# A change to a kernel

A Trainium2 kernel in raw Bass. Each change is traced through the code before it is run; then its result is given, and at the end why.

## The inputs

From the reference program:

~~~python
D_MODEL = 2048
BATCH = 1
SEQ = 512
DEPTH = 1
CTX_LEN = 256
GRID_W = 64
W_CONV = 1024
CONV_K = 3
SSM_H = 16
SSM_P = 64
W_SSM = 1024
SSM_G = W_SSM // SSM_H
W_FFT = 1024
FFT_GROUPS = 4
FFT_GW = W_FFT // FFT_GROUPS
N_BRANCH = 3
RMS_EPS = 1e-6
U_OFF = 4 * W_CONV
IN_WIDTH = 4 * W_CONV + 2 * W_SSM + 2 * W_FFT + N_BRANCH * D_MODEL
kernel_name = "hybrid_conv_s5_fnet_parallel_dit_block"
_drawn_inputs = setup_inputs
def setup_inputs(seed: int = 0) -> dict:
    key = jax.random.key(seed)
    ks = jax.random.split(key, 26)
    f32 = jnp.float32
    nrm = lambda k, shape, std: jax.random.normal(k, shape, f32) * std
    inp = {}
    inp['x'] = nrm(ks[0], (BATCH, SEQ, D_MODEL), 1.0)
    inp['c'] = nrm(ks[1], (BATCH, D_MODEL), 1.0)
    inp['ctx'] = nrm(ks[2], (BATCH, CTX_LEN, D_MODEL), 1.0)
    inp['c_ctx'] = nrm(ks[3], (D_MODEL,), 1.0)
    inp['w_ada'] = nrm(ks[4], (DEPTH, D_MODEL, 3 * D_MODEL), 0.5 * D_MODEL ** -0.5)
    inp['b_ada'] = nrm(ks[5], (DEPTH, 3 * D_MODEL), 0.01)
    inp['g_pre'] = 1.0 + nrm(ks[6], (DEPTH, D_MODEL), 0.02)
    inp['g_post'] = 1.0 + nrm(ks[7], (DEPTH, D_MODEL), 0.02)
    inp['w_in'] = nrm(ks[8], (DEPTH, D_MODEL, IN_WIDTH), D_MODEL ** -0.5)
    inp['conv_w'] = nrm(ks[9], (DEPTH, CONV_K, W_CONV), CONV_K ** -0.5)
    inp['ssm_lam_re'] = -0.5 + nrm(ks[10], (DEPTH, 2, SSM_G, SSM_P), 0.01)
    inp['ssm_lam_im'] = (math.pi * jnp.arange(SSM_P, dtype=f32)
                         + nrm(ks[11], (DEPTH, 2, SSM_G, SSM_P), 0.01))
    inp['ssm_log_dt'] = jax.random.uniform(ks[12], (DEPTH, 2, SSM_G), f32,
                                           minval=math.log(1e-3), maxval=math.log(1e-1))
    inp['ssm_b_re'] = nrm(ks[13], (DEPTH, 2, SSM_G, SSM_P, SSM_H), (2 * SSM_H) ** -0.5)
    inp['ssm_b_im'] = nrm(ks[14], (DEPTH, 2, SSM_G, SSM_P, SSM_H), (2 * SSM_H) ** -0.5)
    inp['ssm_c_re'] = nrm(ks[15], (DEPTH, 2, SSM_G, SSM_H, SSM_P), SSM_P ** -0.5)
    inp['ssm_c_im'] = nrm(ks[16], (DEPTH, 2, SSM_G, SSM_H, SSM_P), SSM_P ** -0.5)
    inp['ssm_d'] = nrm(ks[17], (DEPTH, W_SSM), 1.0)
    inp['glu_wa'] = nrm(ks[18], (DEPTH, W_SSM, W_SSM), W_SSM ** -0.5)
    inp['glu_wb'] = nrm(ks[19], (DEPTH, W_SSM, W_SSM), W_SSM ** -0.5)
    inp['fourier_w'] = nrm(ks[20], (DEPTH, W_FFT, W_FFT), W_FFT ** -0.5)
    inp['proj_a'] = nrm(ks[21], (DEPTH, W_CONV, D_MODEL), W_CONV ** -0.5)
    inp['proj_b'] = nrm(ks[22], (DEPTH, W_SSM, D_MODEL), W_SSM ** -0.5)
    inp['proj_c'] = nrm(ks[23], (DEPTH, W_FFT, D_MODEL), W_FFT ** -0.5)
    inp['w_out'] = nrm(ks[24], (DEPTH, D_MODEL, D_MODEL), D_MODEL ** -0.5)
    return inp
def setup_inputs(seed=0):
    import zlib
    import numpy as np
    out = dict(_drawn_inputs(seed))
    spreads = {}
    factors = {'ctx': 64.0,
     'c_ctx': 64.0,
     'b_ada': 4.727,
     'g_pre': 5.057,
     'g_post': 67.201,
     'ssm_lam_re': 64.0,
     'ssm_lam_im': 37.824,
     'ssm_log_dt': 44.936,
     'ssm_b_re': 55.168,
     'ssm_b_im': 54.864,
     'ssm_c_re': 54.632,
     'ssm_c_im': 52.896,
     'ssm_d': 4.103,
     'glu_wa': 3.598,
     'glu_wb': 5.848,
     'proj_b': 3.57,
     'fourier_w': 2.997,
     'proj_c': 2.998}
    for name, (base, spread) in spreads.items():
        noise = np.random.default_rng([zlib.crc32(name.encode()), seed]).standard_normal(out[name].shape)
        drawn = base * np.exp(spread * noise) if base else spread * noise
        out[name] = __import__('jax').numpy.asarray(drawn.astype(out[name].dtype))
    for name, factor in factors.items():
        out[name] = (out[name] * factor).astype(out[name].dtype)
    return out
~~~

## The kernel

This version passes the check below. Parts that the changes do not touch are left out, as marked.

~~~python
import math
import numpy as np
# ... lines 3 to 8 stand in the diff
D = 2048
T = 512
TC = 256
GRID = 64
W = 1024
H, P, G = 16, 64, 64
FG, FGW = 4, 256
EPS = 1e-6
KD, KW = D // 128, W // 128
TT, CT = T // 128, TC // 128
L = 8
NC, NX = TC // L, T // L
NQ = NC + NX
GB = 128 // H
NB = G // GB
# ... lines 24 to 29 stand in the diff
    def __init__(self, eng, sem):
        self.eng, self.sem, self.n, self.added = eng, sem, 0, 0
    def add(self, ins):
        ins.then_inc(self.sem, 1)
# ... lines 34 to 38 left out
    def link(self, ins):
        self.add(ins)
        self.wait()
def repeat(eng, n, body, counts=(), peel=0):
    starts = [c.n for c, _ in counts]
    if ROLLED:
        for i in range(peel):
            body(i)
        with eng.Fori(peel, n) as i:
            for (c, per), s in zip(counts, starts):
                c.n = i * per + s
                before = c.added
            body(i)
            assert all(c.added - before == per for c, per in counts)
        for (c, per), s in zip(counts, starts):
            c.n = s + n * per
    else:
        for i in range(n):
            body(i)
            for (c, per), s in zip(counts, starts):
                assert c.n == s + (i + 1) * per, (c.n, s, i, per)
ROLLED = True
def sl(i, size):
    return bass.ds(i * size, size)
def program(nc, x, c, ctx, c_ctx, w_ada, b_ada, g_pre, g_post, w_in, conv_w, lam_re, lam_im, log_dt,
            b_re, b_im, c_re, c_im, ssm_d, glu_wa, glu_wb, fourier_w, proj_a, proj_b, proj_c, w_out,
            dft_w, dft_t, out):
    w_ada, w_in, conv_w = w_ada[0], w_in[0], conv_w[0]
# ... lines 67 to 70 left out
    def at(name, shape, off, dt=F32):
        n = int(np.prod(shape[1:])) * 4
        assert off + n <= top, (name, off, n, top)
        return nc.alloc_sbuf_tensor_at(name, shape, dt, offset=off)
    class Region:
        def __init__(self, start):
            self.p = start
        def __call__(self, name, shape, dt=F32):
            t = at(name, shape, self.p, dt)
            self.p += int(np.prod(shape[1:])) * 4
            self.p = (self.p + 31) // 32 * 32
            return t
    keep = Region(base[0])
    ident = keep("ident", [128, 128])
    vecs = keep("vecs", [128, V_END])
    cs = keep("cs", [128, KD, 2])
    small = keep("small", [128, 64])
# ... lines 88 to 98 stand in the diff
    C1 = r("C1", [128, 128, H])
# ... lines 100 to 105 stand in the diff
    start_at = r.p
    r = Region(block_at)
    V = r("V", [128, 2, GB, L * H])
# ... lines 109 to 111 left out
    Z = at("Z", [128, 2, 2, PB, NQ], r.p - 2 * GB * 128 * 4)
# ... lines 113 to 117 left out
    S = r("S", [128, 2, 2, PB, NQ])
    PH = r("PH", [128, 2, 2, PB, NQ])
# ... lines 120 to 132 left out
    lam = r("lam", [128, 2, P])
    ldt = r("ldt", [128, 1])
    ZN = r("ZN", [128, 7, 2, P])
# ... lines 136 to 174 stand in the diff
    def sem(name):
        sems[name] = nc.alloc_semaphore(name)
        return sems[name]
    vec_in, x_in, ssm_in, b_in, ada_used = map(sem, ["vec_in", "x_in", "ssm_in", "b_in", "ada_used"])
    ada_in = [sem(f"ada_in{i}") for i in range(4)]
    w_in_s = [sem(f"w_in{i}") for i in range(NSLOT)]
    w_used = sem("w_used")
    dve_s, act_s, pool_s = map(sem, ["dve_steps", "act_steps", "pool_steps"])
    id_done, vec_ps, vec_cp, sg_done, cs_done = map(sem, ["id_done", "vec_ps", "vec_cp", "sg_done", "cs_done"])
    ada_ps, row_cp, col_ps, col_cp = map(sem, ["ada_ps", "row_cp", "col_ps", "col_cp"])
    zn_done, p0_ps, p0_cp, brw_done = map(sem, ["zn_done", "p0_ps", "p0_cp", "brw_done"])
    pw_tab, bb_done, var_done, rt_done, rs_done, y2_done = map(sem, "pw_tab bb_done var_done rt_done rs_done y2_done".split())
    y_done, h_ps, h_done = map(sem, ["y_done", "h_ps", "h_done"])
    ac_done = sem("ac_done")
    ac_free = [sem(f"ac_free{i}") for i in range(4)]
    (u_cur, ut_ps, ut_cp, u_ps, u_cp, v_done, vt_ps, vt_cp, s_ps, s_cp, k_ps, t_cp, t_add, cp_done, m_in,
# ... lines 191 to 202 stand in the diff
    ph_conv = (NB, lambda i: [q for k in ("xa", "ca", "ba", "za") for q in win(COL[k], (i, 1, 0))])
    def ph_merge(branch, mat):
        return (KD // 4, lambda i: [q for j in range(4) for q in
                                    win(COL["gl"] + branch * D, (i, 4, j)) + [(mat, 0, 0, (i, 4, j))]])
# ... lines 207 to 211 left out
    stream = [ph_u, ph_conv, ph_merge(0, proj_a), ph_glu, ph_merge(1, proj_b), ph_f, ph_fw, ph_merge(2, proj_c)]
    U0, A0 = [0], [0]
    ACCS = (4, 4, 8, 12, 8, 4, 8, 8)
    for (n, units), accs in zip(stream, ACCS):
        U0.append(U0[-1] + n * len(units(0)))
        A0.append(A0[-1] + n * accs)
    MIX = FG
# ... lines 219 to 224 stand in the diff
    def _(sp):
        for rr, src in ((V_BADA, b_ada[0:1, 0:2 * D]), (V_GPRE, g_pre[0:1, :]), (V_CONV, conv_w),
                        (V_SSMD, ssm_d[0:1, :]), (V_C, c[0:1, :]), (V_CC, c_ctx.rearrange("(a n) -> a n", a=1))):
            n = src.shape[0] * src.shape[1] // 128
            sp.dma_start(vrow[rr:rr + n, :], src.rearrange("a (r p) -> (a r) p", p=128)).then_inc(vec_in, 16)
        for i, src in enumerate((lam_re, lam_im)):
            sp.dma_start(lam[:, i, :], src[0].rearrange("d g p -> (d g) p")).then_inc(ssm_in, 16)
        sp.dma_start(ldt[:, :], log_dt[0].rearrange("d (g a) -> (d g) a", a=1)).then_inc(ssm_in, 16)
        for i, src in enumerate((b_re, b_im)):
            sp.dma_start(braw[:, i, :], src[0].rearrange("d g p h -> (d g) (p h)")).then_inc(b_in, 16)
        for i, src in enumerate((c_re, c_im)):
            sp.dma_start(craw[:, :, i, :], src[0].rearrange("d g h p -> (d g) h p")).then_inc(b_in, 16)
        def ada_unit(n):
            q, k = n // 4, n % 4
            col = D + q * 512 if q < 4 else (q - 4) * 512
# ... lines 240 to 245 left out
        for t in range(TT):
            sp.dma_start(xn[:, t, :], x[0, t * 128:(t + 1) * 128, :]).then_inc(x_in, 16)
        for t in range(CT):
# ... lines 249 to 254 stand in the diff
                for j, (mat, row, col, (ii, m, jj)) in enumerate(units(i)):
                    u = i * per + (U0[k] + j)
                    s = (U0[k] + j) % NSLOT
                    cc = (ii * m + jj) * 128 + col
                    if not isinstance(cc, int):
                        sp.compute_val(cc * 4)
                    if not isinstance(u, int) or u >= NSLOT:
                        sp.wait_ge(w_used, u - (NSLOT - 1))
                    cc = (ii * m + jj) * 128 + col
# ... lines 264 to 277 stand in the diff
                sp.wait_ge(w_used, u - (NSLOT - 1))
# ... lines 279 to 287 stand in the diff
            sp.wait_ge(o_done, t + 1)
            sp.dma_start(out[0, t * 128:(t + 1) * 128, :], Og[:, t, :]).then_inc(out_s, 16)
        sp.wait_ge(out_s, 16 * TT)
    @blk.gpsimd
# ... lines 292 to 297 stand in the diff
        pool.wait_ge(pw_tab, 6)
        pool.wait_ge(h_done, KD)
        def phases_of(b):
            pool.wait_ge(x_done, b) if not (isinstance(b, int) and b == 0) else None
            re, im = (PH[:, ri].rearrange("p d l q -> p (d l) q") for ri in range(2))
            n, lev = 1, 0
            while n < NQ:
                m = min(n, NQ - n)
                pr, pi = (w[:, lev, sl(b, 8)].unsqueeze(2).to_broadcast([128, 8, m]) for w in (PWr, PWi))
# ... lines 307 to 315 left out
                if n < NQ:
                    st.link(last)
            last.then_inc(ph_done, 1)
# ... lines 319 to 341 stand in the diff
        pe.wait_ge(id_done, 1)
        pe.wait_ge(vec_in, 96)
        tr(ss[:, 0, 0:V_END], vrow[:, :], ident[0:V_END, 0:V_END]).then_inc(vec_ps, 1)
# ... lines 345 to 385 left out
        for k in range(KD):
# ... lines 387 to 389 left out
            for t in range(TT):
                tr(ss[:, b, t * 128:(t + 1) * 128], xn[:, t, k * 128:(k + 1) * 128], ident[:, :])
# ... lines 392 to 414 stand in the diff
                    n = i * 4 + a
                    if a >= 4 or not isinstance(n, int) or n >= 4:
                        pe.wait_ge(ac_free[a], i)
                for v in range(2):
                    s = 2 * j + v
                    pe.wait_ge(w_in_s[s], i * 16 + 16)
# ... lines 421 to 427 left out
        def conv_turn(b):
# ... lines 429 to 472 left out
            last.then_inc(y_ps, 1)
            pe.wait_ge(yt_cp, 1)
            pe.wait_ge(yt_cp, b + 1)
            for i in range(L):
# ... lines 477 to 503 stand in the diff
        pe.wait_ge(dft_in, 32)
        for gr in range(FG):
            for t in range(TT):
                if gr:
# ... lines 508 to 514 stand in the diff
            for wt in range(2):
                n = 2 * gr + wt
                pe.wait_ge(ac_free[n % 2], A0[6] // 4 + n // 2)
                for t in range(TT):
                    for a in range(2):
                        last = mm(ac[:, n % 2, :], pp[:, t, a * 256 + wt * 128:a * 256 + (wt + 1) * 128],
                                  dftt[:, a, t, :], start=(t == 0 and a == 0), stop=(t == 3 and a == 1))
# ... lines 522 to 580 stand in the diff
        a = nc.scalar.activation
        cp = lambda o, i, scale=1.0: nc.scalar.activation(o, i, ACT.Copy, scale=scale)
# ... lines 583 to 627 left out
        def conv_turn(b):
            first = isinstance(b, int) and b == 0
# ... lines 630 to 657 left out
            for d in range(2):
                act.wait_ge(s_ps, 2 * b + (d + 1))
                for q in range(2):
                    for ri in range(2):
                        for s in range(2):
                            src = ss[64 * ri:64 * ri + 64, 2 * d + q, 0:4 * NQ].rearrange(
# ... lines 664 to 686 left out
            act.wait_ge(w_used, b * 8 + (U0[1] + 8))
            if not first:
                act.wait_ge(a_done, b)
            a(sg[:, :], ac[:, 3, :], ACT.Sigmoid).then_inc(sig_done, 1)
            act.wait_ge(y_ps, b + 1)
            for q in range(2):
                last = cp(yt[:, :, 64 * q:64 * q + 64].rearrange("c i (g h) -> c g i h", g=4),
# ... lines 694 to 733 stand in the diff
                if gr:
                    act.wait_ge(pw_done, 2 * gr)
# ... lines 736 to 753 stand in the diff
                else:
# ... lines 755 to 761 stand in the diff
    @blk.vector
    def _(dve):
        st = Count(dve, dve_s)
        v = nc.vector
        tt, ts_, stt, cpy = v.tensor_tensor, v.tensor_scalar, v.scalar_tensor_tensor, v.tensor_copy
        link = st.link
# ... lines 768 to 841 left out
        for _ in range(3):
# ... lines 843 to 861 left out
        col = lambda n: ss[:, n // 4, (n % 4) * 128:(n % 4 + 1) * 128]
# ... lines 863 to 917 left out
        def powers(dst, A, e0, n, rev, b, d, T1, T2, tmp):
# ... lines 919 to 921 left out
            br, bi = (A_[:, es, cols].rearrange("p e g -> p g e").unsqueeze(3).to_broadcast(shape) for A_ in A)
# ... lines 923 to 928 left out
        def conv_turn(b):
# ... lines 930 to 968 left out
            sr, si, pr, pi, zr, zi = (f(q[:, ri]) for q in (S, PH, Z) for ri in range(2))
# ... lines 970 to 1016 left out
            dve.wait_ge(yT_ps, b + 1)
            uo = uT[:, bass.ds(b * (TC + T) + TC, T)].rearrange("p (c i) -> p c i", i=L)
            stt(uo, uo, vecs[:, bass.ds(b + V_SSMD, 1)], ss[:, 2, :].rearrange("p (i c) -> p c i", i=L),
                ALU.mult, ALU.add).then_inc(y_pre, 1)
        st.add(cpy(vcv[:, :].rearrange("p (b k) -> p k b", k=3),
                   vecs[:, V_CONV:V_CONV + 24].rearrange("p (k b) -> p k b", k=3)))
        st.wait()
# ... lines 1024 to 1038 stand in the diff
                    o = mT[:, bass.ds(i * (4 * T) + j * T, T)]
                    freed(dve, k, i, 2 * j)
                    dve.wait_ge(w_used, i * 12 + (U0[k] + 3 * j + 3))
                    free = ac_free[(2 * j + 1) % 4]
                    if br and (j or not isinstance(i, int) or i):
# ... lines 1044 to 1053 stand in the diff
        def glu_turn(i):
            for j in range(4):
                za, wa, wb = ((3 * j + q) % 4 for q in range(3))
                dve.wait_ge(gl_sig, i * 4 + (j + 1))
                dve.wait_ge(w_used, i * 16 + (U0[3] + 4 * j + 4))
                tt(gtm2[:, :], ac[:, za, :], gsig[:, :], ALU.mult).then_inc(ac_free[za], 1)
                freed(dve, 3, i, 3 * j + 2)
# ... lines 1061 to 1072 stand in the diff
                dve.wait_ge(zc_sig, i * 4 + (j + 1))
# ... lines 1074 to 1083 stand in the diff
        cpy(GG[:, :], flat).then_inc(gg_done, 1)
        dve.wait_ge(gg_done, 1)
        dve.wait_ge(gpr_ps, 1)
        tt(GG[:, :], GG[:, :], flat, ALU.mult).then_inc(gg_done, 1)
        dve.wait_ge(gg_done, 2)
        for cb in range(4):
# ... lines 1090 to 1103 stand in the diff
    block.__exit__(None, None, None)
CONV_STEPS = 9
NAMES = ['x', 'c', 'ctx', 'c_ctx', 'w_ada', 'b_ada', 'g_pre', 'g_post', 'w_in', 'conv_w', 'ssm_lam_re',
# ... lines 1107 to 1126 left out
        args.append(nc.dram_tensor(name, a.shape, mybir.dt.from_np(a.dtype), kind="ExternalInput").ap())
# ... lines 1128 to 1131 left out
~~~

## The check

Each version is built for the chip and then run in the instruction-level simulator with its race detector on. The run must end, and the outputs must be finite and agree with the reference within bounds. A version can fail by a data race, a semaphore race, a deadlock, NaN or inf, wrong values, a read of memory that it has not written, or a refusal by the build. The simulator fills memory that was never written with NaN and refuses most reads of bytes that still belong to an earlier tile.

## Change 1, to the kernel above

~~~diff
--- before.py
+++ after.py
@@ -3,6 +3,7 @@
 import concourse.bass as bass
 from concourse import mybir
 F32 = mybir.dt.float32
+F32R = mybir.dt.float32r
 I32 = mybir.dt.int32
 ALU = mybir.AluOpType
 ACT = mybir.ActivationFunctionType
@@ -24,6 +25,7 @@
 PB = GB // 2
 COL = dict(xa=0, ba=W, ca=2 * W, za=3 * W, u=4 * W, zb=5 * W, f=6 * W, zc=7 * W, gl=8 * W)
 NSLOT = 4
+GC = 256
 UNIT = 8
 V_BADA, V_GPRE, V_CONV, V_SSMD, V_C, V_CC, V_END = 0, 32, 48, 72, 80, 96, 112
 class Count:
@@ -88,11 +90,12 @@
     ones = keep("ones", [128, 128])
     vmod = keep("vmod", [128, 2, KD, 2])
     vcv = keep("vcv", [128, 24])
+    wslot_at = keep.p
     wslot = keep("wslot", [128, NSLOT, UNIT * 128])
+    hx_at = keep.p
     hx = keep("hx", [128, KD, T])
     scan_at = keep.p
     r = Region(scan_at)
-    uT = r("uT", [128, NB * (TC + T)])
     Ar = r("Ar", [128, L + 1, 128])
     Ai = r("Ai", [128, L + 1, 128])
     B1 = r("B1", [128, 128, H])
@@ -100,6 +103,9 @@
     PWr = r("PWr", [128, 7, 64])
     PWi = r("PWi", [128, 7, 64])
     R8 = r("R8", [128, 64])
+    u_at = r.p
+    uT = r("uT", [128, NB * (TC + T)])
+    abr_at = r.p
     Abr = r("Abr", [128, KW * T])
     block_at = r.p
     hc = r("hc", [128, KD, TC])
@@ -136,39 +142,52 @@
     q2 = r("q2", [128, 2, 128])
     zt = [r(f"zt{i}", [128, P]) for i in range(8)]
     ei = r("ei", [128, P], I32)
-    r = Region(scan_at)
+    r = Region(u_at)
     cn = r("cn", [128, CT, D])
     braw = r("braw", [128, 2, P * H])
-    rows = at("rows", [2, 2 * D], block_at - KW * T * 4)
+    rows = at("rows", [2, 2 * D], abr_at)
     r = Region(scan_at - KD * T * 4)
     craw = r("craw", [128, H, 2, P])
     Braw = r("Braw", [128, 128, H])
     Brw2 = r("Brw2", [128, 128, H])
     tq = r("tq", [128, 128, H])
-    abr_at = block_at - KW * T * 4
-    b2nd = at("b2nd", [128, KW * T], scan_at + NB * (TC + T) * 4)
-    gacc = at("gacc", [128, D], scan_at + (NB * (TC + T) + KW * T) * 4)
-    gwt1_at = abr_at + D * 4
-    gwt = [at(f"gwt{i}", [128, D], abr_at + i * D * 4) for i in range(2)]
-    r = Region(block_at)
-    mT = r("mT", [128, KD * T])
-    bact = r("bact", [128, KW * T])
+    wlo = at("wlo", [128, NSLOT, UNIT * 128], wslot_at, F32R)
+    hxh = at("hxh", [128, KD, T], hx_at, F32R)
+    r = Region(scan_at)
+    whi = r("whi", [128, 2, UNIT * 128], F32R)
+    hit = at("hit", [128, 4, T], r.p, F32R)
     gsig = r("gsig", [128, T])
     gtm1 = r("gtm1", [128, T])
     gtm2 = r("gtm2", [128, T])
-    dftt = r("dftt", [128, 2, TT, T])
-    gprod = r("gprod", [128, D])
-    r = Region(scan_at)
-    pp = r("pp", [128, TT, 512])
+    gt = r("gt", [128, T])
     dftw = r("dftw", [128, 2, 512])
-    r = Region(scan_at)
-    Og = r("Og", [128, TT, D])
+    b2_at = u_at - KW * T * 4 // 2
+    assert r.p <= b2_at
+    b2nd = at("b2nd", [128, KW, 2, T], b2_at, F32R)
+    mlo = at("mlo", [128, KD, T], b2_at, F32R)
+    bah = at("bah", [128, KW, T], abr_at, F32R)
+    fT = at("fT", [128, KW * T], abr_at)
+    r = Region(block_at)
+    bal_at = r.p
+    bal = r("bal", [128, KW, T], F32R)
+    dftt = at("dftt", [128, 2, TT, T], bal_at)
+    mT_at = r.p
+    mT = r("mT", [128, KD * T])
+    mhi = at("mhi", [128, KD, T], mT_at, F32R)
+    hxl_at = r.p
+    hxl = r("hxl", [128, KD, T], F32R)
+    pp = at("pp", [128, TT, 512], r.p)
+    gwt = r("gwt", [128, 4, GC])
+    gacc = r("gacc", [128, GC])
+    ssq = at("ssq", [128, 16], hxl_at + (KD + TT) * T * 4)
+    xr = at("xr", [128, TT, D], hx_at)
+    Og = at("Og", [128, TT, D], hxl_at)
+    r = Region(abr_at)
     GG = r("GG", [128, D])
-    sqj = at("sqj", [128, 512], abr_at)
-    ssq = at("ssq", [128, 16], abr_at + 2048)
-    grow = at("grow", [1, D], block_at + (KD * T + KW * T + 3 * T + 2 * TT * T) * 4)
-    baro = at("baro", [1, D], gwt1_at)
-    xr = at("xr", [128, TT, D], block_at + KD * T * 4)
+    gpart = r("gpart", [128, D])
+    grow = r("grow", [1, D])
+    baro = r("baro", [1, D])
+    gate_dram = nc.dram_tensor("gate_dram", (128, D), F32, kind="Internal").ap()
     ss = nc.alloc_psum_tensor("ss", [128, 4, 512], F32)
     ac = nc.alloc_psum_tensor("ac", [128, 4, 512], F32)
     sems = {}
@@ -191,12 +210,14 @@
      x_done, y_ps, yt_cp, yT_ps, y_pre, ph_done, xa_cp, sig_done, bc2) = map(sem, (
         "u_cur ut_ps ut_cp u_ps u_cp v_done vt_ps vt_cp s_ps s_cp k_ps t_cp t_add cp_done m_in "
         "x_done y_ps yt_cp yT_ps y_pre ph_done xa_cp sig_done bc2").split())
+    w_hi, w_lo, hit_done, hl_done, hs_done, b2_done, ba_done, ml_done, o_free, gate_used, gate_out = map(
+        sem, "w_hi w_lo hit_done hl_done hs_done b2_done ba_done ml_done o_free gate_used gate_out".split())
     a_done, gs_done, m_done, ge_in, ge_th, ge_done = map(sem, "a_done gs_done m_done ge_in ge_th ge_done".split())
     gl_sig, gl_done, pw_done, f_cp, p_cp, p_ps, f2_cp, dft_in, zc_sig, zc_done = map(
         sem, "gl_sig gl_done pw_done f_cp p_cp p_ps f2_cp dft_in zc_sig zc_done".split())
-    gw_in = [sem(f"gw_in{i}") for i in range(2)]
-    gw_used, gacc_done, gb_ps, gg_done, gp_in, o_cp, sq_done, o_done, xr_in, out_s, gpr_ps = map(
-        sem, "gw_used gacc_done gb_ps gg_done gp_in o_cp sq_done o_done xr_in out_s gpr_ps".split())
+    gw_in = [sem(f"gw_in{i}") for i in range(4)]
+    gb_ps, gg_done, gp_in, o_cp, sq_done, o_done, xr_in, out_s, gpr_ps = map(
+        sem, "gb_ps gg_done gp_in o_cp sq_done o_done xr_in out_s gpr_ps".split())
     win = lambda col, n: [(w_in, 0, col, n), (w_in, 1024, col, n)]
     phases = []
     ph_u = (KW // 2, lambda i: [q for j in range(2) for q in win(COL["u"], (i, 2, j))])
@@ -219,6 +240,10 @@
     def freed(eng, k, i, a):
         eng.wait_ge(ac_free[a % 4], i * (ACCS[k] // 4) + ((A0[k] + a) // 4 + 1
                                                          + (MIX if k >= 6 and a % 4 < 2 else 0)))
+    def unit(k, i, j):
+        per = len(stream[k][1](0)) if k < 8 else 8
+        return i * per + (U0[k] + j), (U0[k] + j) % NSLOT, \
+            i * (per * 16 // NSLOT) + ((U0[k] + j) // NSLOT + 1) * 16
     block = nc.Block()
     blk = block.__enter__()
     @blk.sync
@@ -249,6 +274,24 @@
             sp.dma_start(cn[:, t, :], ctx[0, t * 128:(t + 1) * 128, :]).then_inc(x_in, 16)
         for n in range(4, 32):
             ada_unit(n)
+        def gate_loads(br, i, j):
+            if j == 0 and (br or not isinstance(i, int)):
+                col = i * GC + (br * 4 - 1) * GC
+                if not isinstance(col, int):
+                    sp.compute_val(col * 4)
+                sp.wait_ge(gate_used, i * KD + br * 4 * KD)
+                sp.dma_start(gate_dram[:, bass.ds(i * GC + (br * 4 - 1) * GC, GC)], gacc[:, :]).then_inc(gate_out, 16)
+            if j == 0 and br == 0 and isinstance(i, int):
+                sp.wait_ge(a_done, NB)
+                sp.wait_ge(y_pre, NB)
+            for r in range(4 * j, 4 * j + 4):
+                if not isinstance(i, int):
+                    sp.compute_val((i * GC + (2 * D + br * 4 * GC)) * 4)
+                if br or not isinstance(i, int) or r > 3:
+                    sp.wait_ge(gate_used, i * KD + (br * 4 * KD + r - 3))
+                sp.dma_start(gwt[:, r % 4, :],
+                             w_ada[r * 128:(r + 1) * 128, bass.ds(i * GC + (2 * D + br * 4 * GC), GC)])\
+                    .then_inc(gw_in[r % 4], 16)
         for k, (turns, units) in enumerate(stream):
             per = len(units(0))
             def body(i):
@@ -264,14 +307,16 @@
                     sp.dma_start(wslot[:, s, :].rearrange("p (k c) -> p k c", k=UNIT),
                                  mat[row:row + 1024, bass.ds(cc, 128)]
                                  .rearrange("(k p) c -> p k c", p=128)).then_inc(w_in_s[s], 16)
-            repeat(sp, turns, body, peel=(1 if k == 0 else 0))
+                    if k in (2, 4) and j % 3 == 2:
+                        gate_loads(k // 2 - 1, i, j // 3)
+            repeat(sp, turns, body, peel=(1 if k in (0, 2) else 0))
             if k == 4:
-                sp.wait_ge(ge_done, 8)
+                sp.wait_ge(gate_used, D // GC * KD)
+                sp.dma_start(gate_dram[:, D - GC:D], gacc[:, :]).then_inc(gate_out, 16)
+            if k == 5:
+                sp.wait_ge(w_used, U0[5])
                 sp.dma_start(dftw[:, :, :], dft_w.rearrange("(k p) c -> p k c", p=128)).then_inc(dft_in, 16)
                 sp.dma_start(dftt[:, :, :, :], dft_t.rearrange("a (k p) c -> p a k c", p=128)).then_inc(dft_in, 16)
-        sp.wait_ge(gacc_done, 1)
-        sp.dma_start(grow[0:1, :], g_post[0:1, :]).then_inc(gp_in, 16)
-        sp.dma_start(baro[0:1, :], b_ada[0:1, 2 * D:3 * D]).then_inc(gp_in, 16)
         for cb in range(4):
             for j in range(8):
                 u = U0[-1] + cb * 8 + j
@@ -279,9 +324,13 @@
                 sp.dma_start(wslot[:, u % NSLOT, :].rearrange("p (k c) -> p k c", k=2),
                              w_out[j * 256:(j + 1) * 256, cb * 512:(cb + 1) * 512]
                              .rearrange("(k p) c -> p k c", p=128)).then_inc(w_in_s[u % NSLOT], 16)
-            if cb == 0:
-                sp.wait_ge(m_done, 32)
-                sp.wait_ge(gg_done, 2)
+                if cb == 0 and j == 3:
+                    sp.wait_ge(w_used, U0[-1])
+                    sp.wait_ge(gate_out, 16 * (D // GC))
+                    sp.dma_start(grow[0:1, :], g_post[0:1, :]).then_inc(gp_in, 16)
+                    sp.dma_start(baro[0:1, :], b_ada[0:1, 2 * D:3 * D]).then_inc(gp_in, 16)
+                    sp.dma_start(gpart[:, :], gate_dram[:, :]).then_inc(gp_in, 16)
+            if cb == 1:
                 for t in range(TT):
                     sp.dma_start(xr[:, t, :], x[0, t * 128:(t + 1) * 128, :]).then_inc(xr_in, 16)
         for t in range(TT):
@@ -292,6 +341,7 @@
     def _(pool):
         st = Count(pool, pool_s)
         g = nc.gpsimd
+        g.memset(ones[:, :], 1.0)
         st.link(g.memset(ident[:, :], 0.0))
         g.affine_select(out=ident[:, :], in_=ident[:, :], compare_op=ALU.not_equal, fill=1.0, base=0,
                         pattern=[[-1, 128]], channel_multiplier=1).then_inc(id_done, 1)
@@ -319,23 +369,43 @@
         g.memset(PH[:, 0, :, :, 0:1].rearrange("p d l q -> p (d l) q"), 1.0)
         st.link(g.memset(PH[:, 1, :, :, 0:1].rearrange("p d l q -> p (d l) q"), 0.0))
         repeat(pool, NB, phases_of, [(st, 13)])
-        for t in (5, 7):
-            freed(pool, 2, 3, t)
-        def load(k):
-            pool.dma_start(gwt[k % 2][:, :], w_ada[k * 128:(k + 1) * 128, 2 * D:3 * D]).then_inc(gw_in[k % 2], 16)
-        load(0)
-        load(1)
-        for k in range(KD):
-            pool.wait_ge(gw_in[k % 2], 16 * (k // 2 + 1))
-            if k == 0:
-                st.link(g.tensor_scalar(gacc[:, :], gwt[0][:, :], cs[:, 0, 0:1], 0.0, ALU.mult, ALU.add))
+        def lo(k, i, j):
+            u, s, _ = unit(k, i, j)
+            pool.wait_ge(w_hi, u - (U0[2] - 1))
+            g.tensor_tensor(wlo[:, s, :], wslot[:, s, :], whi[:, (U0[k] + j) % 2, :].bitcast(F32), ALU.subtract)\
+                .then_inc(w_lo, 1)
+        def gate_tile(br, i, r):
+            n = i * KD + (br * 4 * KD + r)
+            pool.wait_ge(gw_in[r % 4], i * 64 + (br * 256 + r // 4 * 16 + 16))
+            scale = cs[:, r, 0:1].to_broadcast([128, GC])
+            if r == 0:
+                if br or not isinstance(i, int):
+                    pool.wait_ge(gate_out, i * 16 + br * 64)
+                g.tensor_tensor(gacc[:, :], gwt[:, 0, :], scale, ALU.mult).then_inc(gate_used, 1)
             else:
-                st.link(g.tensor_scalar(gprod[:, :], gwt[k % 2][:, :], cs[:, k, 0:1], 0.0, ALU.mult, ALU.add))
-            if k + 2 < KD:
-                load(k + 2)
-            if k:
-                st.link(g.tensor_tensor(gacc[:, :], gacc[:, :], gprod[:, :], ALU.add))
-        g.memset(ones[:, :], 1.0).then_inc(gacc_done, 1)
+                st.link(g.tensor_tensor(gwt[:, r % 4, :], gwt[:, r % 4, :], scale, ALU.mult))
+                pool.wait_ge(gate_used, n)
+                g.tensor_tensor(gacc[:, :], gacc[:, :], gwt[:, r % 4, :], ALU.add).then_inc(gate_used, 1)
+        def merge_turn(k):
+            def body(i):
+                for j in range(4):
+                    lo(k, i, 3 * j)
+                    lo(k, i, 3 * j + 1)
+                    for r in (0, 1):
+                        gate_tile(k // 2 - 1, i, 4 * j + r)
+                    lo(k, i, 3 * j + 2)
+                    for r in (2, 3):
+                        gate_tile(k // 2 - 1, i, 4 * j + r)
+            return body
+        pool.wait_ge(y_pre, NB)
+        pool.wait_ge(a_done, NB)
+        for k in range(2, 9):
+            turns = stream[k][0] if k < 8 else 4
+            per = len(stream[k][1](0)) if k < 8 else 8
+            if k in (2, 4):
+                repeat(pool, turns, merge_turn(k), [(st, KD - 1)], peel=(1 if k == 2 else 0))
+            else:
+                repeat(pool, turns, lambda i: [lo(k, i, j) for j in range(per)])
     @blk.tensor
     def _(pe):
         mm, tr = nc.tensor.matmul, nc.tensor.transpose
@@ -392,23 +462,39 @@
             for t in range(CT):
                 last = tr(ss[:, b + 1, t * 128:(t + 1) * 128], cn[:, t, k * 128:(k + 1) * 128], ident[:, :])
             last.then_inc(h_ps, 1)
-        def product(k, i, j, nu, a, rhs, wait_free=True):
-            per, accs = len(stream[k][1](0)), (4, 4, 8, 12, 8, 4, 8, 8)[k]
+        def product(k, i, j, nu, a, rhs, ready=None):
             bank = a % 4
-            n = i * accs + (A0[k] + a)
-            if A0[k] + a >= 4 or not isinstance(n, int) or n >= 4:
-                pe.wait_ge(ac_free[bank], (n - bank) // 4 if isinstance(n, int)
-                           else i * (accs // 4) + (A0[k] + a - bank) // 4)
+            mix = MIX if k >= 6 and bank < 2 else 0
+            if A0[k] + a >= 4 or not isinstance(i, int) or i:
+                pe.wait_ge(ac_free[bank], i * (ACCS[k] // 4) + ((A0[k] + a) // 4 + mix))
             for v in range(nu):
-                u = i * per + (U0[k] + j + v)
-                s = (U0[k] + j + v) % NSLOT
-                pe.wait_ge(w_in_s[s], i * (per * 16 // NSLOT) + ((U0[k] + j + v) // NSLOT + 1) * 16)
+                u, s, arrived = unit(k, i, j + v)
+                h = (U0[k] + j + v) % 2
+                ends = lambda q: dict(start=(v == 0 and q == 0), stop=(v == nu - 1 and q == UNIT - 1))
+                if k < 2:
+                    pe.wait_ge(w_in_s[s], arrived)
+                    for q in range(UNIT):
+                        last = mm(ac[:, bank, :], wslot[:, s, q * 128:(q + 1) * 128], rhs(v * UNIT + q), **ends(q))
+                    last.then_inc(w_used, 1)
+                    continue
+                pe.wait_ge(w_hi, u - (U0[2] - 1))
                 for q in range(UNIT):
-                    last = mm(ac[:, bank, :], wslot[:, s, q * 128:(q + 1) * 128], rhs(v * UNIT + q),
-                              start=(v == 0 and q == 0), stop=(v == nu - 1 and q == UNIT - 1))
+                    if ready:
+                        ready(v * UNIT + q)
+                    w = whi[:, h, q * 128:(q + 1) * 128]
+                    xh, xl = rhs(v * UNIT + q)
+                    mm(ac[:, bank, :], w, xh, start=(v == 0 and q == 0), stop=False)
+                    mm(ac[:, bank, :], w, xl, start=False, stop=False)
+                pe.wait_ge(w_lo, u - (U0[2] - 1))
+                for q in range(UNIT):
+                    last = mm(ac[:, bank, :], wlo[:, s, q * 128:(q + 1) * 128], rhs(v * UNIT + q)[0],
+                              start=False, stop=(v == nu - 1 and q == UNIT - 1))
                 last.then_inc(w_used, 1)
         pe.wait_ge(h_done, KD)
         x_of = lambda q: hx[:, q, :]
+        xs_of = lambda q: (hxh[:, q, :], hxl[:, q, :])
+        ba_of = lambda q: (bah[:, q, :], bal[:, q, :])
+        b2_of = lambda q: (b2nd[:, q, 0, :], b2nd[:, q, 1, :])
         def u_turn(i):
             for j in range(2):
                 for a in (2 * j, 2 * j + 1):
@@ -477,27 +563,29 @@
                 last = tr(ss[:, 2, i * NX:(i + 1) * NX], yt[:, i, :], ident[0:NX, 0:NX])
             last.then_inc(yT_ps, 1)
         repeat(pe, NB, conv_turn)
-        def merge(k, branch, ready):
+        def merge(k, ready, peel=0):
             def body(i):
+                first = isinstance(i, int) and i == 0
                 for j in range(4):
-                    product(k, i, 3 * j, 2, 2 * j, x_of)
-                    if j == 0 and isinstance(i, int) and i == 0 or (j == 0 and not isinstance(i, int)):
+                    product(k, i, 3 * j, 2, 2 * j, xs_of,
+                            (lambda q: pe.wait_ge(hs_done, q + 1)) if k == 2 and first and j == 0 else None)
+                    if j == 0:
                         pe.wait_ge(*ready)
-                    product(k, i, 3 * j + 2, 1, 2 * j + 1, lambda q: branch[:, q * T:(q + 1) * T])
-            repeat(pe, KD // 4, body)
-        merge(2, Abr, (a_done, NB))
+                    product(k, i, 3 * j + 2, 1, 2 * j + 1, ba_of)
+            repeat(pe, KD // 4, body, peel=peel)
+        merge(2, (hs_done, KD + KW), peel=1)
         def glu_turn(i):
             for j in range(4):
-                product(3, i, 4 * j, 2, 3 * j, x_of)
+                product(3, i, 4 * j, 2, 3 * j, xs_of)
                 if j == 0:
-                    pe.wait_ge(ge_done, 8)
+                    pe.wait_ge(b2_done, KW)
                 for w in range(2):
-                    product(3, i, 4 * j + 2 + w, 1, 3 * j + 1 + w, lambda q: b2nd[:, q * T:(q + 1) * T])
+                    product(3, i, 4 * j + 2 + w, 1, 3 * j + 1 + w, b2_of)
         repeat(pe, KW // 4, glu_turn)
-        merge(4, bact, (gl_done, KW))
+        merge(4, (ba_done, KW))
         def f_turn(i):
             for j in range(4):
-                product(5, i, 2 * j, 2, j, x_of)
+                product(5, i, 2 * j, 2, j, xs_of)
         repeat(pe, KW // 4, f_turn)
         for a in range(4):
             freed(pe, 5, 1, a)
@@ -508,7 +596,7 @@
                     pe.wait_ge(p_cp, 4 * (gr - 1) + t + 1)
                 for q in range(2):
                     kk = 2 * gr + q
-                    last = mm(ss[:, t, :], bact[:, kk * T + t * 128:kk * T + (t + 1) * 128], dftw[:, q, :],
+                    last = mm(ss[:, t, :], fT[:, kk * T + t * 128:kk * T + (t + 1) * 128], dftw[:, q, :],
                               start=(q == 0), stop=(q == 1))
                 last.then_inc(p_ps, 1)
             pe.wait_ge(p_cp, 4 * gr + 4)
@@ -522,59 +610,49 @@
                 last.then_inc(pw_done, 1)
         def fw_turn(i):
             for j in range(4):
-                prod6(i, 3 * j, 2, 2 * j, x_of)
+                product(6, i, 3 * j, 2, 2 * j, xs_of)
                 if j == 0:
                     pe.wait_ge(ac_free[0], A0[6] // 4 + MIX)
                     pe.wait_ge(ac_free[1], A0[6] // 4 + MIX)
-                prod6(i, 3 * j + 2, 1, 2 * j + 1, lambda q: b2nd[:, q * T:(q + 1) * T])
-        DF = MIX
-        def prod(k, i, j, nu, a, rhs):
-            per, accs = len(stream[k][1](0)), 8
-            bank = a % 4
-            pe.wait_ge(ac_free[bank], i * 2 + (A0[k] + a - bank) // 4 + (DF if bank < 2 else 0))
-            for v in range(nu):
-                s = (U0[k] + j + v) % NSLOT
-                pe.wait_ge(w_in_s[s], i * (per * 16 // NSLOT) + ((U0[k] + j + v) // NSLOT + 1) * 16)
-                for q in range(UNIT):
-                    last = mm(ac[:, bank, :], wslot[:, s, q * 128:(q + 1) * 128], rhs(v * UNIT + q),
-                              start=(v == 0 and q == 0), stop=(v == nu - 1 and q == UNIT - 1))
-                last.then_inc(w_used, 1)
-        prod6 = lambda *a: prod(6, *a)
+                product(6, i, 3 * j + 2, 1, 2 * j + 1, b2_of)
         repeat(pe, KW // 4, fw_turn)
-        def c_turn(i):
-            for j in range(4):
-                prod(7, i, 3 * j, 2, 2 * j, x_of)
-                if j == 0:
-                    for t in (5, 7):
-                        freed(pe, 6, 1, t)
-                prod(7, i, 3 * j + 2, 1, 2 * j + 1, lambda q: bact[:, q * T:(q + 1) * T])
-        repeat(pe, KD // 4, c_turn)
-        pe.wait_ge(gacc_done, 1)
-        pe.wait_ge(gp_in, 32)
-        for q in range(4):
-            mm(ss[:, q, :], ones[:, :], gacc[:, q * 512:(q + 1) * 512], start=True, stop=False)
-            last = mm(ss[:, q, :], ones[0:1, :], baro[0:1, q * 512:(q + 1) * 512], start=False, stop=True)
-        last.then_inc(gb_ps, 1)
-        pe.wait_ge(gg_done, 1)
-        for q in range(4):
-            last = mm(ss[:, q, :], ones[0:1, :], grow[0:1, q * 512:(q + 1) * 512], start=True, stop=True)
-        last.then_inc(gpr_ps, 1)
-        pe.wait_ge(m_done, 32)
+        merge(7, (ba_done, 2 * KW))
         for cb in range(4):
-            for t in range(TT):
-                pe.wait_ge(ac_free[t], A0[8] // 4 + cb + (DF if t < 2 else 0))
+            acc = (ac, ss)[cb % 2]
+            if cb == 1:
+                pe.wait_ge(gg_done, 2)
             for j in range(8):
-                u = U0[-1] + cb * 8 + j
-                pe.wait_ge(w_in_s[u % NSLOT], (u // NSLOT + 1) * 16)
+                u, s, _ = unit(8, cb, j)
+                pe.wait_ge(w_hi, u - (U0[2] - 1))
+                pe.wait_ge(w_lo, u - (U0[2] - 1))
+                if cb == 0:
+                    pe.wait_ge(ml_done, 2 * j + 2)
                 for t in range(TT):
+                    if j == 0 and cb == 0:
+                        pe.wait_ge(ac_free[t], A0[8] // 4 + (MIX if t < 2 else 0))
+                    if j == 0 and cb > 1:
+                        pe.wait_ge(o_free, 4 * (cb - 2) + t + 1)
                     for q in range(2):
                         kk = 2 * j + q
-                        last = mm(ac[:, t, :], mT[:, kk * T + t * 128:kk * T + (t + 1) * 128],
-                                  wslot[:, u % NSLOT, q * 512:(q + 1) * 512],
-                                  start=(kk == 0), stop=(kk == KD - 1))
+                        mh, ml = (m[:, kk, t * 128:(t + 1) * 128] for m in (mhi, mlo))
+                        wh, wl = whi[:, u % 2, q * 512:(q + 1) * 512], wlo[:, s, q * 512:(q + 1) * 512]
+                        mm(acc[:, t, :], mh, wh, start=(kk == 0), stop=False)
+                        mm(acc[:, t, :], mh, wl, start=False, stop=False)
+                        last = mm(acc[:, t, :], ml, wh, start=False, stop=(kk == KD - 1))
                     if j == 7 and t < 3:
                         last.then_inc(ac_done, 1)
                 last.then_inc(w_used, 1)
+                if cb == 0 and j == 5:
+                    pe.wait_ge(gp_in, 48)
+                    for q in range(4):
+                        mm(ss[:, q, :], ones[:, :], gpart[:, q * 512:(q + 1) * 512], start=True, stop=False)
+                        last = mm(ss[:, q, :], ones[0:1, :], baro[0:1, q * 512:(q + 1) * 512], start=False, stop=True)
+                    last.then_inc(gb_ps, 1)
+                if cb == 0 and j == 6:
+                    pe.wait_ge(gg_done, 1)
+                    for q in range(4):
+                        last = mm(ss[:, q, :], ones[0:1, :], grow[0:1, q * 512:(q + 1) * 512], start=True, stop=True)
+                    last.then_inc(gpr_ps, 1)
     @blk.scalar
     def _(act):
         st = Count(act, act_s)
@@ -694,40 +772,64 @@
                           ss[0:NX, q, :].rearrange("c (g i h) -> c g i h", g=4, i=L))
             last.then_inc(yt_cp, 1)
         repeat(act, NB, conv_turn)
-        act.wait_ge(y_pre, NB)
-        def tanhs():
-            for b in range(NB):
-                act.wait_ge(ge_in, b + 1)
-                a(gtm1[:, :], gtm1[:, :], ACT.Tanh, scale=math.sqrt(2.0 / math.pi)).then_inc(ge_th, 1)
-        tanhs()
+        def hi(k, i, j, first=False):
+            u, s, arrived = unit(k, i, j)
+            if not first:
+                act.wait_ge(w_used, u - 1)
+            act.wait_ge(w_in_s[s], arrived)
+            cp(whi[:, (U0[k] + j) % 2, :], wslot[:, s, :]).then_inc(w_hi, 1)
+        act.wait_ge(cp_done, NB)
+        hi(2, 0, 0, True)
+        hi(2, 0, 1, True)
+        for n in range(KD + KW):
+            if n == KD:
+                act.wait_ge(a_done, NB)
+            if n >= 4:
+                act.wait_ge(hl_done, n - 3)
+            cp(hit[:, n % 4, :], hx[:, n, :] if n < KD else Abr[:, sl(n - KD, T)]).then_inc(hit_done, 1)
+        act.wait_ge(hl_done, KD + KW)
         def merge(k):
             def body(i):
                 for j in range(4):
+                    hi(k, i, 3 * j + 2)
+                    hi(k, i, 3 * j + 3)
                     act.wait_ge(w_used, i * 12 + (U0[k] + 3 * j + 2))
                     if j:
                         freed(act, k, i, 2 * j - 1)
                     elif not isinstance(i, int) or i:
                         freed(act, k, i - 1, 7)
                     a(gsig[:, :], ac[:, (2 * j) % 4, :], ACT.Sigmoid).then_inc(ac_free[(2 * j) % 4], 1)
+                    hi(k, i, 3 * j + 4)
+                    if k == 2 and j % 2:
+                        act.wait_ge(ge_in, i * 2 + (j + 1) // 2)
+                        a(gtm1[:, :], gtm1[:, :], ACT.Tanh, scale=math.sqrt(2.0 / math.pi)).then_inc(ge_th, 1)
             repeat(act, KD // 4, body, peel=1)
         merge(2)
         def glu_turn(i):
             for j in range(4):
+                hi(3, i, 4 * j + 2)
+                hi(3, i, 4 * j + 3)
                 act.wait_ge(w_used, i * 16 + (U0[3] + 4 * j + 2))
                 if j or not isinstance(i, int) or i:
                     act.wait_ge(gl_done, i * 4 + j)
                 a(gsig[:, :], ac[:, (3 * j) % 4, :], ACT.Sigmoid).then_inc(gl_sig, 1)
+                hi(3, i, 4 * j + 4)
+                hi(3, i, 4 * j + 5)
                 act.wait_ge(w_used, i * 16 + (U0[3] + 4 * j + 4))
                 a(gtm1[:, :], ac[:, (3 * j + 2) % 4, :], ACT.Sigmoid).then_inc(ac_free[(3 * j + 2) % 4], 1)
         freed(act, 2, 3, 7)
-        repeat(act, KW // 4, glu_turn)
+        act.wait_ge(b2_done, KW)
+        repeat(act, KW // 4, glu_turn, peel=1)
         act.wait_ge(gl_done, 8)
         merge(4)
         def f_turn(i):
             for j in range(4):
+                hi(5, i, 2 * j + 2)
+                hi(5, i, 2 * j + 3)
                 act.wait_ge(w_used, i * 8 + (U0[5] + 2 * j + 2))
-                cp(bact[:, bass.ds(i * (4 * T) + j * T, T)], ac[:, j, :]).then_inc(ac_free[j], 1)
+                cp(fT[:, bass.ds(i * (4 * T) + j * T, T)], ac[:, j, :]).then_inc(ac_free[j], 1)
         repeat(act, KW // 4, f_turn)
+        act.wait_ge(gate_out, 16 * (D // GC))
         for gr in range(FG):
             for t in range(TT):
                 act.wait_ge(p_ps, 4 * gr + t + 1)
@@ -736,18 +838,25 @@
                 cp(pp[:, t, :], ss[:, t, :]).then_inc(p_cp, 1)
         def fw_turn(i):
             for j in range(4):
+                hi(6, i, 3 * j + 2)
+                hi(6, i, 3 * j + 3)
                 act.wait_ge(w_used, i * 12 + (U0[6] + 3 * j + 2))
                 if j:
                     freed(act, 6, i, 2 * j - 2)
                 elif not isinstance(i, int) or i:
                     freed(act, 6, i - 1, 6)
                 a(gsig[:, :], ac[:, (2 * j) % 4, :], ACT.Sigmoid).then_inc(zc_sig, 1)
+                hi(6, i, 3 * j + 4)
         freed(act, 4, 3, 7)
         repeat(act, KW // 4, fw_turn, peel=1)
         freed(act, 6, 1, 6)
         merge(7)
-        act.wait_ge(gg_done, 2)
         for cb in range(4):
+            for j in range(2, 10):
+                if cb * 8 + j < 32:
+                    hi(8, cb, j)
+            if cb == 0:
+                act.wait_ge(ml_done, KD)
             for t in range(TT):
                 if t < 3:
                     act.wait_ge(ac_done, 3 * cb + t + 1)
@@ -755,7 +864,7 @@
                     act.wait_ge(w_used, U0[-1] + 8 * cb + 8)
                 if cb or t:
                     act.wait_ge(sq_done, 4 * cb + t)
-                a(sqj[:, :], ac[:, t, :], ACT.Square, accum_out=ssq[:, 4 * t + cb:4 * t + cb + 1])\
+                a(gtm2[:, :], (ac, ss)[cb % 2][:, t, :], ACT.Square, accum_out=ssq[:, 4 * t + cb:4 * t + cb + 1])\
                     .then_inc(sq_done, 1)
         act.wait_ge(var_done, 2)
         a(small[:, 46:50], small[:, 40:44], ACT.Sqrt).then_inc(rt_done, 1)
@@ -1024,15 +1133,31 @@
         repeat(dve, NB, conv_turn, [(st, CONV_STEPS)])
         dve.wait_ge(a_done, NB)
         dve.wait_ge(y_pre, NB)
-        for b in range(NB):
-            y = uT[:, b * (TC + T) + TC:(b + 1) * (TC + T)]
+        dve.wait_ge(y_ps, NB)
+        dve.wait_ge(yt_cp, NB)
+        dve.wait_ge(yT_ps, NB)
+        dve.wait_ge(w_used, U0[2])
+        for n in range(KD + KW):
+            src = hx[:, n, :] if n < KD else Abr[:, sl(n - KD, T)]
+            hi, lo = (hxh[:, n, :], hxl[:, n, :]) if n < KD else (bah[:, n - KD, :], bal[:, n - KD, :])
+            dve.wait_ge(hit_done, n + 1)
+            tt(lo, src, hit[:, n % 4, :].bitcast(F32), ALU.subtract).then_inc(hl_done, 1)
+            cpy(hi, src).then_inc(hs_done, 1)
+        def split(hi, lo):
+            link(cpy(hi, gt[:, :]))
+            return tt(lo, gt[:, :], hi.bitcast(F32), ALU.subtract)
+        def gelu_in(b):
+            y = uT[:, bass.ds(b * (TC + T) + TC, T)]
             link(tt(gtm1[:, :], y, y, ALU.mult))
             link(ts_(gtm1[:, :], gtm1[:, :], 0.044715, 1.0, ALU.mult, ALU.add))
             tt(gtm1[:, :], gtm1[:, :], y, ALU.mult).then_inc(ge_in, 1)
-            o = b2nd[:, b * T:(b + 1) * T]
+        def gelu_out(b):
+            y = uT[:, bass.ds(b * (TC + T) + TC, T)]
             dve.wait_ge(ge_th, b + 1)
-            link(stt(o, gtm1[:, :], 1.0, y, ALU.add, ALU.mult))
-            ts_(o, o, 0.5, None, ALU.mult).then_inc(ge_done, 1)
+            link(stt(gt[:, :], gtm1[:, :], 1.0, y, ALU.add, ALU.mult))
+            link(ts_(gt[:, :], gt[:, :], 0.5, None, ALU.mult))
+            o = b2nd[:, bass.ds(b, 1), :, :].rearrange("p a h t -> p (a h) t")
+            split(o[:, 0, :], o[:, 1, :]).then_inc(b2_done, 1)
         def merge(k, br):
             def body(i):
                 for j in range(4):
@@ -1044,10 +1169,18 @@
                         dve.wait_ge(m_done, i * 4 + (16 * (br - 1) + j))
                     tt(o if br == 0 else gtm2[:, :], ac[:, (2 * j + 1) % 4, :], gsig[:, :], ALU.mult)\
                         .then_inc(free, 1)
+                    if br == 0 and j % 2:
+                        gelu_in(i * 2 + j // 2)
+                        gelu_out(i * 2 + j // 2)
                     if br:
                         freed(dve, k, i, 2 * j + 1)
-                        tt(o, o, gtm2[:, :], ALU.add).then_inc(m_done, 1)
-            repeat(dve, KD // 4, body)
+                        tt(o if br == 1 else gt[:, :], o, gtm2[:, :], ALU.add).then_inc(m_done, 1)
+                    if br == 2:
+                        dve.wait_ge(m_done, i * 4 + (16 + j + 1))
+                        n = bass.ds(i * 4 + j, 1)
+                        split(mhi[:, n, :].rearrange("p a t -> p (a t)"),
+                              mlo[:, n, :].rearrange("p a t -> p (a t)")).then_inc(ml_done, 1)
+            repeat(dve, KD // 4, body, [(st, (10, 0, 4)[br])])
         merge(2, 0)
         freed(dve, 2, 3, 5)
         freed(dve, 2, 3, 7)
@@ -1061,12 +1194,18 @@
                 tt(gtm1[:, :], ac[:, wa, :], gtm1[:, :], ALU.mult).then_inc(ac_free[wa], 1)
                 freed(dve, 3, i, 3 * j)
                 freed(dve, 3, i, 3 * j + 1)
-                tt(bact[:, bass.ds(i * (4 * T) + j * T, T)], gtm1[:, :], gtm2[:, :], ALU.mult).then_inc(gl_done, 1)
-        repeat(dve, KW // 4, glu_turn)
+                tt(gt[:, :], gtm1[:, :], gtm2[:, :], ALU.mult).then_inc(gl_done, 1)
+                dve.wait_ge(gl_done, i * 4 + (j + 1))
+                n = bass.ds(i * 4 + j, 1)
+                split(bah[:, n, :].rearrange("p a t -> p (a t)"),
+                      bal[:, n, :].rearrange("p a t -> p (a t)")).then_inc(ba_done, 1)
+        repeat(dve, KW // 4, glu_turn, [(st, 4)])
         merge(4, 1)
         for n in range(2 * FG):
             dve.wait_ge(pw_done, n + 1)
-            cpy(b2nd[:, n * T:(n + 1) * T], ac[:, n % 2, :]).then_inc(ac_free[n % 2], 1)
+            link(cpy(b2nd[:, n, 0, :], ac[:, n % 2, :]))
+            tt(b2nd[:, n, 1, :], ac[:, n % 2, :], b2nd[:, n, 0, :].bitcast(F32), ALU.subtract)\
+                .then_inc(ac_free[n % 2], 1)
         def fw_turn(i):
             for j in range(4):
                 zc, fw = (2 * j) % 4, (2 * j + 1) % 4
@@ -1074,10 +1213,12 @@
                 tt(gtm2[:, :], ac[:, zc, :], gsig[:, :], ALU.mult).then_inc(ac_free[zc], 1)
                 freed(dve, 6, i, 2 * j)
                 dve.wait_ge(w_used, i * 12 + (U0[6] + 3 * j + 3))
-                tt(bact[:, bass.ds(i * (4 * T) + j * T, T)], ac[:, fw, :], gtm2[:, :], ALU.mult)\
-                    .then_inc(ac_free[fw], 1)
+                tt(gt[:, :], ac[:, fw, :], gtm2[:, :], ALU.mult).then_inc(ac_free[fw], 1)
                 freed(dve, 6, i, 2 * j + 1)
-        repeat(dve, KW // 4, fw_turn)
+                n = bass.ds(i * 4 + j, 1)
+                split(bah[:, n, :].rearrange("p a t -> p (a t)"),
+                      bal[:, n, :].rearrange("p a t -> p (a t)")).then_inc(ba_done, 1)
+        repeat(dve, KW // 4, fw_turn, [(st, 4)])
         merge(7, 2)
         flat = ss[:, :, :].rearrange("p q c -> p (q c)")
         dve.wait_ge(gb_ps, 1)
@@ -1090,14 +1231,13 @@
             for t in range(TT):
                 dve.wait_ge(sq_done, 4 * cb + t + 1)
                 w = slice(cb * 512, cb * 512 + 512)
-                tt(Og[:, t, w], ac[:, t, :], GG[:, w], ALU.mult).then_inc(ac_free[t], 1)
+                tt(Og[:, t, w], (ac, ss)[cb % 2][:, t, :], GG[:, w], ALU.mult).then_inc(o_free, 1)
         link(v.tensor_reduce(small[:, 40:44], ssq[:, :].rearrange("p (t c) -> p t c", t=TT),
                              mybir.AxisListType.X, ALU.add))
         ts_(small[:, 40:44], small[:, 40:44], 1.0 / D, EPS, ALU.mult, ALU.add).then_inc(var_done, 1)
         dve.wait_ge(var_done, 2)
         link(rsqrt(4, 2))
-        for t in range(TT):
-            dve.wait_ge(ac_free[t], A0[8] // 4 + 4 + (4 if t < 2 else 0))
+        dve.wait_ge(o_free, 4 * TT)
         dve.wait_ge(xr_in, 64)
         for t in range(TT):
             stt(Og[:, t, :], Og[:, t, :], small[:, 52 + t:53 + t], xr[:, t, :], ALU.mult, ALU.add).then_inc(o_done, 1)
~~~

### Trace

1. Hunks in order.
- Constants: `F32R`, `GC = 256`.
- Layout: `uT` moves behind `R8`. `wlo` aliases `wslot`, `hxh` aliases `hx`, and `bah`/`fT` alias `Abr`. `whi`, `hit`, `gsig`..`gt` and `dftw` sit at `scan_at`. `b2nd`/`mlo`, `bal`/`dftt`, `mhi`, `hxl`, `pp`, `gwt`, `gacc`, `ssq`, `xr`, `Og`, `GG`, `gpart`, `grow`, `baro` are new or moved. `gate_dram` is internal DRAM.
- Semaphores: eleven new names, four `gw_in`, and `unit()`.
- SP: `gate_loads` in k=2 and k=4; moved dft, gate and `xr` loads.
- Pool: early `ones`; `lo`, `gate_tile`.
- PE: split products; `acc` alternates between `ac` and `ss`.
- ACT: `hi`, `hit`, interleaved tanh, `fT`, Square into `gtm2`.
- DVE: split of `hx`/`Abr`, gelu inside merge 0, `gt`, `b2nd` pairs, `o_free`.

2. Space. From `scan_at`: `Ar`, `Ai` 4608 each, `B1`, `C1` 8192 each, `PWr`, `PWi` 1792 each, `R8` 256, so `u_at` = 29440. `uT` adds 24576, so `abr_at` = 54016 and `block_at` = 70400. Past the block start: `bal` ends at 16384, `mT` at 49152, `hxl` at 81920, `pp` at 90112, and `ssq` = 49152+40960 ends at 90176. The keep area is 2208+16384+32768 = 51360. The end is base + 51360 + 70400 + 90176 = base + 211936, against 212992 usable as the Trainium skill's SBUF page counts it. That leaves 1056 bytes for base. The lines defining `base` and `top` are left out, so a small risk stays.

3. Early aliases. `cn` 16384 plus `braw` 8192 fill exactly the 24576 bytes of `uT` and end at `abr_at`, where `rows` starts. The relation to `uT` is the old one. `craw`..`tq` total 32768, exactly `hx`.

4. Low scan area. `whi` is 0..8192, `hit` 8192..16384 over `gsig`, `gtm1`, `gtm2`, `gt`; `dftw` ends at 20480 and `b2_at` is 21248, so the assert holds. ACT writes `whi` over `Ar`/`Ai` after `act.wait_ge(cp_done, NB)`. The incrementing line of `cp_done` is left out, so its coverage of the last table reads cannot be shown.

5. Does gelu output destroy unread `uT`? `b2nd[b]` ends at 25344+4096b. The next unread y starts at 33536+3072b. The gap is 8192-1024b, which for b=7 is still positive. For y of b itself, the last read is `link(stt(gt...))`, before the split writes. Clean.

6. Unit numbers. U0 = 0, 16, 80, 128, 160, 208, 224, 248, 296, all multiples of 4. `hi` emits 0,1 first, then in a merge 2,3,4 | 5,6,7 | 8,9,10 | 11,12,13, the last two being units 0 and 1 of the next turn or phase. Glu emits 2..17, f 2..9, and the final phase 2..9 per cb with a cut at 32. Each unit appears once. For u=82, `act.wait_ge(w_used, u - 1)` is 81: unit 80 is finished, which is the `whi` half being replaced. PE waits `w_lo` before `w_used`, so Pool's read of `whi` is also covered.

7. Can this ring lock? In merge turn j, unit 3j+2 needs `hi(3j+2)`, waiting for unit 3j, already processed. `hi(3j+3)` waits for 3j+1, which precedes the sigmoid anyway. In glu, `hi(4j+5)` waits for unit 4j+3, in accumulator 3j+2, whose bank was freed by DVE's `wa` step of j-1. That step needed ACT's earlier `gtm1`. In f, u=224 waits 223, already fed by the previous j. No cycle.

8. Gate tiles. Slot r=4 waits `gate_used` 1, r=7 waits 4; turn i=1 r=0 waits 13, the count after r=12. `gw_in` gives 64 per tile, matching `i * 64 + (br * 256 + ...)`. Before turn 1 SP waits 16, stores `gacc`, and Pool r=0 waits `gate_out` 16. Pool's sixteenth tile of turn 0 needs units up to 11, loaded before SP blocks. Totals are 128 uses and 8 stores. The column for br=1, i=0 is 3*GC. This chain holds.

9. `gacc` accumulation. The product is linked, then `pool.wait_ge(gate_used, n)` covers the previous sum. Links per turn are 15 = `KD - 1`.

10. DVE split of `hx`: `tt(lo, src, hit...)` is followed at once by `cpy(hi, src)`, where `hi` is the same bytes as `src`. Is this write after read ordered? The Trainium skill calls the Vector queue strict FIFO and says the next operation does not start until the pipe empties; its stale cases are reads after writes. Here the later instruction writes and reads the source at the same positions. The passing kernel waits `m_done` before reusing `gtm2`, a more cautious habit, so a strict detector could object here. ACT's read is ordered by `hit_done`, conv's PE reads by `w_used, U0[2]`. PE waits only `hs_done`, issued by the later `cpy`, for `hxl` too; in-order completion supplies it.

11. `gt` reuse. After a split tail reads `gt`, the next write comes behind another DVE operation whose increment `freed` waits for, in glu, fw and merge 7. Gelu has links. Link counts: gelu 5 twice = 10, glu 4, fw 4, last merge 4, agreeing with the `repeat` arguments.

12. Later aliases. `dftt` over `bal` is loaded after `w_used` 208, the end of k=4. `fT` over `bah` is written after 210. `pp` over `gwt`/`gacc` follows ACT's `gate_out` 128. `mlo` over `b2nd` is written after phase-7 units. `GG`, `gpart`, `grow`, `baro` cover `abr_at`..+32768, ending at `mT_at`; the loads wait for 296. `xr` over `hx` and `Og` over `hxl` come after phase 7 as well.

13. PSUM. A0[6]=144, A0[8]=192. `product` adds MIX to banks 0 and 1, matching eight extra accumulations at `n % 2`. In the last phase cb=0 uses `ac`; gate and `grow` use `ss` up to `gg_done` 2; cb=1 waits `gg_done` 2; cb=2 waits `o_free` 1..4. DVE's `Og` multiply reads each bank only after `sq_done`, so with these waits ACT and DVE never share a bank unordered in the last phase.

14. Final counts. `gp_in` gets 3 DMAs = 48, `o_free` reaches 16 = `4 * TT`, `ml_done` 16 covers `2 * j + 2` at j=7. `ones` is set before the linked `ident` memset on the same in-order queue, before any use.

15. Numerics. High/low parts give three float32r products with only low×low dropped, accumulated in fp32. Each low part comes from a subtraction of the rounded high, and every F32R operand is written as F32R by ACT, DVE or Pool. `hit` and `hxh` are rounded by different engines, which matters only if their roundings differ.

16. Weighing. No certain fault appears. The riskiest new access is the in-place `cpy(hi, src)` behind `tt(lo, src, ...)`. After it come the unseen `top`/`base` and the unseen `cp_done` line. The forecast is a pass.

Verdict before the run: it passes the check (chance of passing: 71 in 100).

### Result

The version passed the check.

## Why change 1 passed

A near version failed with a data race:

~~~text
RaceCondition: Single-core race (core 0)
WRITE(gwt_131) without proper synchronization with prior op WRITE(cy_87) which is DVE instruction #635, but this WRITE is only synchronized with DVE instructions through #633. The current op is SDMA packets on HWDGE queue of SP (qSPDynamicHW) engines 0,1,2,3,4,5,6,7,8,9,10,11,12,13,14,15 (#134 on engine 0).
[cut]
~~~

From that version to this one:

~~~diff
--- before.py
+++ after.py
@@ -282,4 +282,7 @@
                 sp.wait_ge(gate_used, i * KD + br * 4 * KD)
                 sp.dma_start(gate_dram[:, bass.ds(i * GC + (br * 4 - 1) * GC, GC)], gacc[:, :]).then_inc(gate_out, 16)
+            if j == 0 and br == 0 and isinstance(i, int):
+                sp.wait_ge(a_done, NB)
+                sp.wait_ge(y_pre, NB)
             for r in range(4 * j, 4 * j + 4):
                 if not isinstance(i, int):
~~~

The layout hunk puts `gwt` at `block_at` + 81920, in space that also holds `cy`, as the message shows; the layout line of `cy` is left out. Turn 0 of k=2 is peeled, so SP issues the loads for r = 0 to 3 with an integer `i` and no `gate_used` wait: `if br or not isinstance(i, int) or r > 3`. Its other recent wait, for unit 82, is `w_used` 79. That counts PE products, and says nothing of the last vector work of conv. Pool's own `y_pre` and `a_done` waits order its reads, not SP's writes.

The near version lacks only `sp.wait_ge(a_done, NB)` and `sp.wait_ge(y_pre, NB)` under `if j == 0 and br == 0 and isinstance(i, int)`. Its message names this pair: a write of `gwt_131` on SP's queue against `cy_87`, DVE instruction #635, synchronized only through #633. In the passing version `y_pre` at 8 comes from the final printed DVE instruction of the last conv turn, on a queue the Trainium skill calls strict FIFO. Deciding rule: a DMA overwrite needs synchronization that covers the last earlier access of those bytes by each compute engine. On a chip without those lines the overwrite could corrupt `cy` or a gate tile (not run).

The trace in hindsight. The forecast was right, but no step closed the decisive risk. Step 8 traced `gate_used`, `gw_in` and `gate_out` for the gate ring, yet never the first four loads against conv scratch or the added `a_done` and `y_pre` waits. Step 8 also says "`gw_in` gives 64 per tile"; a tile's load adds 16, and 64 is what each slot's semaphore gains per turn. Step 10 quotes the Vector page without its exception, that a next operation which is not held starts before the pipe empties. Step 12 says "`mlo` over `b2nd` is written after phase-7 units"; the first split comes inside phase 7, after `w_used` 251 of 296. That is still past phase 6, the last reader of `b2nd`, ending at 248. Step 16 ranks the in-place `cpy(hi, src)` as the riskiest new access; the near run shows the `gwt` load was more fragile. Steps 2 and 4 rested on left-out lines (`top`, `base`, `cp_done`); the pass settles the space for the build and the checker's view of steps 4 and 10.

To carry over. When a prefetch buffer is laid over an earlier phase's scratch, check the first DMAs, which skip the ring's reuse wait, for a wait in the issuing queue that covers the last access of that scratch by each engine; a wait in the consumer does not order the load.
